# A change to a kernel

A Trainium2 kernel in raw Bass. Each change is traced through the code before it is run; then its result is given, and at the end why.

## The inputs

From the reference program:

~~~python
D_MODEL = 1024
BATCH = 1
SEQ = 256
DEPTH = 1
HEAD_DIM = 64
N_HEADS = D_MODEL // HEAD_DIM
N_HEADS_MOBA = N_HEADS // 2
N_HEADS_DIL = N_HEADS - N_HEADS_MOBA
MOBA_BLOCK = 256
MOBA_TOPK = 3
Q_BLOCK = 128
DILATED_BRANCHES = ((128, 1), (512, 4), (2048, 16))
D_FF = ((8 * D_MODEL // 3 + 255) // 256) * 256
ROPE_THETA = 10000.0
RMS_EPS = 1e-6
NEG_INF = -1e30
ATTN_SCALE = 1.0 / math.sqrt(HEAD_DIM)
kernel_name = "hybrid_moba_dilated_parallel_heads"
_drawn_inputs = setup_inputs
def setup_inputs(seed: int = 0) -> dict:
    key = jax.random.key(seed)
    ks = jax.random.split(key, 12)
    f32 = jnp.float32
    x = jax.random.normal(ks[0], (BATCH, SEQ, D_MODEL), f32)
    attn_norm = 1.0 + 0.02 * jax.random.normal(ks[1], (D_MODEL,), f32)
    w_in = jax.random.normal(ks[2], (D_MODEL, 3 * D_MODEL), f32) * D_MODEL ** -0.5
    moba_out_norm = 1.0 + 0.02 * jax.random.normal(ks[3], (N_HEADS_MOBA * HEAD_DIM,), f32)
    dil_out_norm = 1.0 + 0.02 * jax.random.normal(ks[4], (N_HEADS_DIL * HEAD_DIM,), f32)
    w_out = jax.random.normal(ks[5], (D_MODEL, D_MODEL), f32) * D_MODEL ** -0.5
    ffn_norm = 1.0 + 0.02 * jax.random.normal(ks[6], (D_MODEL,), f32)
    w_gate = jax.random.normal(ks[7], (D_MODEL, D_FF), f32) * D_MODEL ** -0.5
    w_up = jax.random.normal(ks[8], (D_MODEL, D_FF), f32) * D_MODEL ** -0.5
    w_down = jax.random.normal(ks[9], (D_FF, D_MODEL), f32) * D_FF ** -0.5
    final_norm = 1.0 + 0.02 * jax.random.normal(ks[10], (D_MODEL,), f32)
    return {"x": x, "attn_norm": attn_norm, "w_in": w_in,
            "moba_out_norm": moba_out_norm, "dil_out_norm": dil_out_norm,
            "w_out": w_out, "ffn_norm": ffn_norm, "w_gate": w_gate,
            "w_up": w_up, "w_down": w_down, "final_norm": final_norm}
def setup_inputs(seed=0):
    import zlib
    import numpy as np
    out = dict(_drawn_inputs(seed))
    spreads = {}
    factors = {'moba_out_norm': 5.565, 'dil_out_norm': 5.325, 'ffn_norm': 4.907, 'final_norm': 2.935}
    for name, (base, spread) in spreads.items():
        noise = np.random.default_rng([zlib.crc32(name.encode()), seed]).standard_normal(out[name].shape)
        drawn = base * np.exp(spread * noise) if base else spread * noise
        out[name] = __import__('jax').numpy.asarray(drawn.astype(out[name].dtype))
    for name, factor in factors.items():
        out[name] = (out[name] * factor).astype(out[name].dtype)
    return out
~~~

## The kernel

This version passes the check below. Parts that the changes do not touch are left out, as marked.

~~~python
import concourse.bass as bass
from concourse import mybir
from contextlib import ExitStack
SEQ, D_MODEL, HEAD_DIM, D_FF = 256, 1024, 64, 2816
EPS = 1e-6
MEAN_SCALE = D_MODEL ** -0.5
P = 128
SH = SEQ // P
KT = D_MODEL // P
NB = 512
GW = D_MODEL // 2
GH = GW // HEAD_DIM
# ... lines 13 to 15 left out
RING = 12
QUAD = 4
NQ = RING // QUAD
FC = 256
NCH = D_FF // FC
FT = FC // P
# ... lines 22 to 28 left out
FIRST_QUADS = 2
OUT_BLOCKS = KT * D_MODEL // NB
GU_BLOCKS = KT
# ... lines 32 to 38 left out
G_PAIRS = GU_BLOCKS // 2
# ... lines 40 to 43 left out
VALUE_BANK = 7, 6
SCORE_BANKS = (4, 5), (4, 5), (6, 7)
NH = NB // 2
SC_TILES = 6
RAW_B12, RAW_B11, RAW_B21, RAW_B22, RAW_P, RAW_Q, RAW_R, RAW_S = range(8)
H_A11, H_A22, H_A12, H_G, H_E, H_F, H_H = range(7)
X_A21, X_A11, X_A22, X_A12 = range(4)
FORMS_A, FORMS_B = range(RAW_B11, RAW_P + 1), range(RAW_Q, RAW_S + 1)
LAST_FORMED = NCH - 2
# ... lines 53 to 55 left out
PRODUCTS = {1: (H_A11, RAW_B11), 2: (H_A12, RAW_B21), 3: (H_H, RAW_B22), 4: (H_A22, RAW_S),
            5: (H_E, RAW_P), 6: (H_F, RAW_R), 7: (H_G, RAW_Q)}
PRODUCT_BANK = {1: 0, 2: 1, 5: 2, 3: 3, 7: 6, 6: 7, 4: 5}
# ... lines 59 to 67 left out
def chunk_made(c, j):
    return FIRST_LATE + (5, 6, 1, 2)[j] if c == 1 else STEP1_PAIR + (c - 1) * G_PAIRS + j + 1
# ... lines 70 to 72 left out
ROOM = (LANDINGS + SQUARES) * NB + 2 * D_MODEL
DRAW = ROOM - 8 * NB
SQ = 32
JS = P // SQ
# ... lines 77 to 79 left out
G_ATTN, G_MIX, G_FFN, G_END = 0, KT, 2 * KT, 3 * KT
# ... lines 81 to 177 left out
def build(nc, x, first, weights, final_norm, table, out):
# ... lines 179 to 181 left out
    with ctx:
        def sb(name, shape, dt=f32):
            return ctx.enter_context(nc.sbuf_tensor(name, shape, dt))
        def sem(name):
            return ctx.enter_context(nc.semaphore(name))
        front = sb("front", [P, FRONT_W])
        raw = sb("raw", [P, RING, NB])
# ... lines 189 to 194 left out
        h_hi = sb("h_hi", [P, 2, 8, P], f32r)
        h_lo = sb("h_lo", [P, 2, 8, P], f32r)
        xs = sb("xs", [P, SH, D_MODEL])
        rot = sb("rot", [P, 2, SH, GW])
# ... lines 199 to 219 left out
        ssq = sb("ssq", [P, 10])
        ssq2 = sb("ssq2", [P, 10])
        ms = sb("ms", [P, 2])
        msq = sb("msq", [P, 10])
        rstd = sb("rstd", [P, 10])
# ... lines 225 to 230 stand in the diff
        o_sums = rot[:, 1, 1, SEQ:GW].rearrange("p (s t) -> p s t", s=SH)
        hid, silu = rope_a[:].rearrange("p (s f) -> p s f", s=SH), rope_b[:].rearrange("p (s f) -> p s f", s=SH)
        gain_out = vals[:, 0, :, :].rearrange("p s d -> p (s d)")
        h_turned, squares = landed[:, 0, :, :], landed[:, 1, :, :]
        h_sums = room[:, 2 * NB:3 * NB].rearrange("p (x i b) -> p x i b", x=4, b=SQ)
        up = room[:, 3 * NB:4 * NB].rearrange("p (s f) -> p s f", s=SH)
        part_p1, part_u, part_w, part_v = probs[:, 1, :], probs[:, 2, :], probs[:, 3, :], room[:, 4 * NB:5 * NB]
        down_raw = room[:, DRAW:ROOM].rearrange("p (b n) -> p b n", n=NB)
        down_hi = o_hi[:].rearrange("p a s -> p (a s)").rearrange("p (b n) -> p b n", n=NB)
        down_lo = o_lo[:].rearrange("p a s -> p (a s)").rearrange("p (b n) -> p b n", n=NB)
        more_hi = qkT_hi[:].rearrange("p a h s -> p (a h s)").rearrange("p (b n) -> p b n", n=NB)
        more_lo = qkT_lo[:].rearrange("p a h s -> p (a h s)").rearrange("p (b n) -> p b n", n=NB)
        def last_parts(j):
            if j == 0:
                return w_hi[:, 3, :], w_lo[:, 3, :]
# ... lines 246 to 251 stand in the diff
            if c < LAST_FORMED:
                return w_hi[:, 0:QUAD, :], w_lo[:, 0:QUAD, :]
            return more_hi, more_lo
        def gate_up_bank(c, s):
            return bank[GU_FIRST[c][s] if c < 2 else GU_BANK]
        def gate_up_at(c, k, n):
            if c % 2 == 0:
                return tuple(w[:, QUAD + k:QUAD + k + n, :] for w in (w_hi, w_lo))
            if k < QUAD:
                return tuple(w[:, k:k + n, :] for w in (w_hi, w_lo))
            return tuple(w[:, k - QUAD:k - QUAD + n, :] for w in (more_hi, more_lo))
# ... lines 263 to 277 left out
        bank = [ctx.enter_context(nc.psum_tensor(f"bank{i}", [P, NB], f32)) for i in range(8)]
# ... lines 279 to 294 left out
        lo_ready = sem("lo_ready")
# ... lines 296 to 327 left out
        sq_done = sem("sq_done")
        consts_ready = sem("consts_ready")
        msq_step = sem("msq_step")
        rstd_ready = sem("rstd_ready")
        res_done = sem("res_done")
# ... lines 333 to 337 left out
        ht_pe = sem("ht_pe")
        ht_hi = sem("ht_hi")
        ht_lo = sem("ht_lo")
        h_sum = sem("h_sum")
        last_hi = sem("last_hi")
        last_lo = sem("last_lo")
        in_down = sem("in_down")
        w_sum = sem("w_sum")
        down_hi_ready = sem("down_hi_ready")
        down_lo_ready = sem("down_lo_ready")
        down_done = sem("down_done")
        part_done = sem("part_done")
        p1_copied = sem("p1_copied")
        combined = sem("combined")
        combined_pool = sem("combined_pool")
        end_done = sem("end_done")
        ms_end = sem("ms_end")
        gained = sem("gained")
        gained_pool = sem("gained_pool")
        fin_ready = sem("fin_ready")
        fin_dve = sem("fin_dve")
        out_sent = sem("out_sent")
        RSTD_ORDER = ["attn", "o0", "o1", "ffn", "final"]
        rstd_count = {n: i + 1 for i, n in enumerate(RSTD_ORDER)}
# ... lines 362 to 365 left out
        def _(sp):
# ... lines 367 to 384 left out
            for pos in range(1, NQ):
                for h in range(2):
                    sp.wait_ge(lo_ready, 2 * pos + h + 1)
                    pair(NQ + pos, pos, h)
            sp.dma_start(tab[:, C_MASK:C_END], table[:, C_MASK:C_END]).then_inc(in_mask, 16)
            def ring_quad(r, pos):
                for h in range(2):
                    sp.wait_ge(lo_ready, r * (RING // 2) + (2 * pos + h + 1 - RING // 2))
                    pair(r * NQ + pos, pos, h)
            def place_squares(c):
                sp.wait_ge(hid_turned, SH * (c + 1))
                if c == 0:
                    sp.wait_ge(valued, SC_TILES)
                else:
                    sp.wait_ge(ht_lo, 2 * c - 1)
                for i in range(JS):
                    sp.dma_start(h_turned[:, i, :], squares[i * SQ:(i + 1) * SQ, :, :]).then_inc(in_h, 16)
            def gate_up_pair(c, j):
                sp.wait_ge(lo_ready, STEP1_PAIR + (c - 2) * G_PAIRS + j + 1)
                pair((STEP1 + (c - 1) * STEP_BLOCKS) // QUAD + j // 2, j // 2, j % 2)
            def down_blocks(c):
                if c == 0:
# ... lines 407 to 417 stand in the diff
                sp.dma_start(turned_sums[n, :, :].rearrange("c (i a) -> i c a", a=SQ),
                             rsum_squares[:, n, :]).then_inc(out_sums[n], 16)
            def sums_back(n):
                sp.wait_ge(out_sums[n], 16)
                if n < SH:
                    sp.wait_ge(turned, 6)
                else:
                    sp.wait_ge(o_ready, n - 1)
                for r in range(2):
                    sp.dma_start(rsums_turned[64 * r:64 * r + 64, n % 2, :].rearrange("d (p q) -> d p q", q=P),
                                 turned_sums[n, n * GH + r:(n + 1) * GH:2, :].partition_broadcast(64)).then_inc(in_sums[n], 16)
            def item(it):
                kind, n = it
                if kind == "place":
                    sp.wait_ge(p_turned, n + 1)
                    if n >= LANDINGS:
                        sp.wait_ge(valued, (n - LANDINGS) // 2 + 1)
                    for i in range(JS):
                        sp.dma_start(*place(n, i)).then_inc(in_p[n % LANDINGS], 16)
# ... lines 437 to 445 left out
            for h in range(2):
                sp.wait_ge(lo_ready, ring_made(FIRST_LATE - 6 + h))
                pair(STEP1 // QUAD + 1, 2, h)
            for h in range(2):
                sp.wait_ge(lo_ready, ring_made(FIRST_LATE - 4 + h))
                pair(FIRST_LATE // 2, 0, h)
            for h in range(2):
                sp.wait_ge(lo_ready, ring_made(FIRST_LATE - 2 + h))
                pair(STEP1 // QUAD, 1, h)
            down_blocks(0)
            for j in range(G_PAIRS):
                gate_up_pair(2, j)
            place_squares(0)
# ... lines 459 to 466 stand in the diff
                    gate_up_pair(c + 2, 3)
                if c in (4, 5):
                    sp.wait_ge(lo_ready, STEP1_PAIR - 2 + (c - 4) + 1)
                    pair(BLOCKS // QUAD - 1, 2, c - 4)
                if c < NCH - 1:
                    place_squares(c)
            for c in range(1, NCH):
                step(c)
# ... lines 475 to 483 stand in the diff
                return three_products(dst, a_hi, a_lo, w_hi[:, slot, :], w_lo[:, slot, :], first, last)
            def three_products(dst, a_hi, a_lo, w1, w2, first, last):
                pe.matmul(dst, a_hi, w1, start=first, stop=False)
                pe.matmul(dst, a_hi, w2, start=False, stop=False)
                return pe.matmul(dst, a_lo, w1, start=False, stop=last)
            def x_turn(j):
                dst = bank[4 + j]
                for a in range(2):
                    for s in range(SH):
                        kt = 2 * j + a
                        ins = pe.transpose(dst[:, a * SEQ + s * P:a * SEQ + (s + 1) * P],
                                           xs[:, s, kt * P:(kt + 1) * P], ident)
                ins.then_inc(xt_pe, 1)
            def item(it):
# ... lines 498 to 512 left out
                elif kind == "score":
# ... lines 514 to 523 left out
                    for i in range(NB // keys):
                        for r in range(2):
                            head = attention_tile(2 * u + r)[1][i]
                            rows = slice(64 * r, 64 * r + 64)
                            dst = bank[SCORE_BANKS[u][r]][:, i * keys:(i + 1) * keys]
# ... lines 529 to 538 left out
                elif kind == "values":
# ... lines 540 to 551 left out
                    for i in range(NB // keys):
                        for b in range(kb):
                            for r in range(2):
                                T, head = g * SC_TILES + 2 * u + r, attention_tile(2 * u + r)[1][i]
                                x = i * kb + b
                                dst = bank[VALUE_BANK[half]][64 * r:64 * r + 64, head // 2 * P:(head // 2 + 1) * P]
# ... lines 558 to 589 left out
            def qkv_block(i):
# ... lines 591 to 602 left out
                for s in range(SH):
                    cols = slice(s * P, (s + 1) * P)
# ... lines 605 to 607 left out
            def out_block(i, s):
# ... lines 609 to 619 left out
                k, cols = g * 4 + kk, slice(s * P, (s + 1) * P)
# ... lines 621 to 630 left out
            for i in range(QKV_BLOCKS, FFN0, QUAD):
                for h in range(SH * QUAD):
                    out_block(i + h % QUAD, h // QUAD)
# ... lines 634 to 636 left out
            def gate_up(c, k, s):
                cols = slice(s * P, (s + 1) * P)
                w1, w2 = gate_up_at(c, k, 1)
                dst = gate_up_bank(c, s)
                ins = three_products(dst[:], x_hi[:, k, cols], x_lo[:, k, cols], w1[:, 0, :], w2[:, 0, :],
# ... lines 642 to 644 left out
            def gate_up_half(c, s, h):
                for k in range(QUAD * h, QUAD * h + QUAD):
                    if s == 0 and k % 2 == 0:
                        pe.wait_ge(lo_ready, chunk_made(c, k // 2))
                    gate_up(c, k, s)
            def product(c, n, w1, w2):
                h, _ = PRODUCTS[n]
                return three_products(bank[PRODUCT_BANK[n]][:], h_hi[:, c % 2, h, :], h_lo[:, c % 2, h, :], w1, w2,
                                      c == 0, c == NCH - 2 and n not in (2, 3, 4))
            def down_first(c):
                pe.wait_ge(ht_lo, 2 * c + 2)
                for part, order in enumerate(((1, 2), (5, 3))):
                    pe.wait_ge(down_lo_ready, parts_made(c, part))
                    for n in order:
                        at = PRODUCTS[n][1] - FORMS_A[0]
                        ins = product(c, n, down_hi[:, at, :], down_lo[:, at, :])
                ins.then_inc(down_done, 1)
            def down_second(c):
# ... lines 663 to 665 left out
                hi, lo = second_forms_at(c)
                for n in (7, 6, 4):
                    at = PRODUCTS[n][1] - FORMS_B[0]
                    ins = product(c, n, hi[:, at, :], lo[:, at, :])
                ins.then_inc(down_done, 1)
            def turn_last_hidden():
                pe.wait_ge(hid_ready, SH * NCH)
                pe.wait_ge(evacuated, 2 * NCH)
                for t in range(FT):
                    for s in range(SH):
                        ins = pe.transpose(bank[GU_BANK][:, (t * SH + s) * P:(t * SH + s + 1) * P],
                                           hid[:, s, t * P:(t + 1) * P], ident)
                ins.then_inc(ht_pe, 1)
            def last_downs():
# ... lines 680 to 696 stand in the diff
                pe.wait_ge(last_lo, 1)
                def plain(dst, t, s, n, cols, first, last):
                    x = t * SH + s
                    return three_products(dst[:, cols], h_hi[:, 0, x, :], h_lo[:, 0, x, :],
                                          *(part[:, cols] for part in last_parts(2 * t + n)), first, last)
                whole = slice(0, NB)
                for s, n, to in ((0, 0, PRODUCT_BANK[4]), (0, 1, GU_BANK), (1, 0, PRODUCT_BANK[2])):
# ... lines 704 to 709 stand in the diff
                pe.wait_ge(p1_copied, 1)
                pe.wait_ge(combined, 5)
                for t in range(FT):
                    ins = plain(bank[PRODUCT_BANK[1]], t, 1, 1, slice(NH, NB), t == 0, t == FT - 1)
                ins.then_inc(end_done, 1)
            def first_chunk(k, s):
                if s == 0:
                    if k % 2 == 0:
                        pe.wait_ge(lo_ready, ring_made(FFN0 // 2 + k // 2))
                    pe.wait_ge(xt_lo, KT + k + 1)
# ... lines 720 to 723 left out
            for k in range(QUAD):
# ... lines 725 to 729 left out
            for s in range(SH):
                for k in range(QUAD, KT):
# ... lines 732 to 749 left out
        def _(act):
# ... lines 751 to 765 left out
            def ffn_turn(n):
                act.wait_ge(xt_pe, n + 1)
                for a in range(2):
                    k = 2 * n + a
                    act.activation(x_hi[:, k, :], bank[4 + n][:, a * SEQ:(a + 1) * SEQ], ACT.Copy,
                                   scale=gain[:, G_FFN + k:G_FFN + k + 1]).then_inc(xt_hi, 1)
            squared = [0]
            def sum_squares(src, width, dst, scale=1.0):
# ... lines 774 to 776 left out
                act.activation(junk[:, 0:width], src, ACT.Square, scale=scale,
                               accum_out=dst).then_inc(sq_done, 1)
            def first_hi(k):
                act.wait_ge(in_first[x_load[k]], 16)
                act.activation(x_hi[:, k, :], first_x[k], ACT.Copy,
                               scale=gain[:, G_ATTN + k:G_ATTN + k + 1]).then_inc(xt_hi, 1)
# ... lines 783 to 801 left out
            def item(it):
                kind = it[0]
                if kind == "take":
# ... lines 805 to 808 left out
                    for s in range(SH):
                        act.activation(vals[:, g, s, :], bank[2 * (j % 2) + s][:], ACT.Copy,
                                       scale=rstd[:, s:s + 1]).then_inc(v_taken, 1)
# ... lines 812 to 816 left out
                elif kind == "turn":
# ... lines 818 to 822 left out
                    scale = 1.0 if qk_i else HEAD_DIM ** -0.5
                    if s == 0:
                        act.activation(qkT_first[:, qk_i, :, :], src, ACT.Copy, scale=scale).then_inc(qk_first, 1)
                        act.wait_ge(qk_first, 2 * g + qk_i + 1)
                        src, scale = qkT_first[:, qk_i, :, :], 1.0
                    act.activation(qkT_hi[:, qk_i, :, s * P:(s + 1) * P], src, ACT.Copy, scale=scale).then_inc(qk_hi, 1)
                elif kind == "score":
                    _, g, u = it
                    for t in (2 * u, 2 * u + 1):
# ... lines 832 to 834 left out
                        for i, head in enumerate(heads):
                            piece = probs[:, T % 4, i * keys:(i + 1) * keys]
                            ins = act.activation(piece, piece, ACT.Exp, bias=neg_max[:, g, half, head:head + 1],
                                                 scale=-1.0, accum_out=sums[:, g, half, head:head + 1])
# ... lines 839 to 865 left out
            def gate_up_hi(c, j):
                at = chunk_place(c, j)
# ... lines 868 to 878 left out
            def evacuate(c, s):
                if c == 0 and s == 0:
                    act.wait_ge(rstd_ready, rstd_count["ffn"])
# ... lines 882 to 886 left out
                act.activation(silu[:, s, :], src[:, 0:FC], ACT.Silu, scale=rstd[:, 6 + s:7 + s])
                act.activation(up[:, s, :], src[:, FC:2 * FC], ACT.Copy,
                               scale=rstd[:, 6 + s:7 + s]).then_inc(evacuated, 1)
            def hidden_hi(c):
# ... lines 891 to 893 left out
                act.activation(h_hi[:, c % 2, H_A11:H_A12 + 1, :].rearrange("p x (i b) -> p x i b", b=SQ),
                               placed[:, X_A11:X_A12 + 1, :, :], ACT.Copy).then_inc(ht_hi, 1)
            def hidden_sums_hi(c):
                act.wait_ge(h_sum, 3 * c + 3)
                act.activation(h_hi[:, c % 2, H_G:H_H + 1, :].rearrange("p x (i b) -> p x i b", b=SQ),
                               h_sums, ACT.Copy).then_inc(ht_hi, 1)
            def down_first_hi(c, part):
                if part:
                    act.wait_ge(w_sum, 3 * c + 1)
                else:
                    act.wait_ge(in_down, 16 * c + 16)
                if c == 0:
                    act.wait_ge(blk_done, FFN0)
# ... lines 907 to 913 stand in the diff
                if c < LAST_FORMED - 1:
# ... lines 915 to 921 stand in the diff
                if j < 2:
                    act.wait_ge(gu_done, 2 * NCH - 2)
                    act.activation(last_parts(j)[0], raw[:, 8 + j, :], ACT.Copy).then_inc(hi_ready, 1)
                else:
                    act.wait_ge(gu_done, 2 * NCH)
                    act.activation(w_hi[:, QUAD:QUAD + 2, :], raw[:, 10:12, :], ACT.Copy).then_inc(hi_ready, 1)
            def last_hidden_hi():
                act.wait_ge(ht_pe, 1)
                act.activation(h_hi[:, 0, 0:FT * SH, :].rearrange("p x b -> p (x b)"), bank[GU_BANK][:],
                               ACT.Copy).then_inc(last_hi, 1)
# ... lines 932 to 941 left out
            act.dma_start(gain_out, final_norm.partition_broadcast(P)).then_inc(in_gout, 16)
# ... lines 943 to 957 left out
            def step(c):
# ... lines 959 to 983 left out
                if c < NCH - 1:
# ... lines 985 to 989 left out
                    down_second_hi(c - 1)
                    down_first_hi(c - 1, 1)
                evacuate(c, 1)
                if c == NCH - 1:
# ... lines 994 to 1000 stand in the diff
                act.wait_ge(res_done, done)
# ... lines 1002 to 1021 stand in the diff
            dve.memset(rsums[:], 1.0).then_inc(inverted, 1)
            def split_lo(slot, pos, ready):
                dve.wait_ge(hi_ready, ready)
                dve.tensor_tensor(w_lo[:, slot:slot + 2, :], raw[:, 2 * pos:2 * pos + 2, :],
                                  w_hi[:, slot:slot + 2, :].bitcast(f32), ALU.subtract).then_inc(lo_ready, 1)
            def split_pair(p):
                split_lo(2 * p % RING, ring_place(p), ring_made(p))
            def ffn_turn(n):
                dve.wait_ge(xt_hi, KT - 1 + 2 * n + 2)
                for a in range(2):
                    k = 2 * n + a
                    dve.scalar_tensor_tensor(x_lo[:, k, :], bank[4 + n][:, a * SEQ:(a + 1) * SEQ],
                                             gain[:, G_FFN + k:G_FFN + k + 1], x_hi[:, k, :].bitcast(f32),
                                             ALU.mult, ALU.subtract).then_inc(xt_lo, 1)
            def first_lo(k):
# ... lines 1037 to 1039 left out
                dve.scalar_tensor_tensor(x_lo[:, k, :], first_x[k], gain[:, G_ATTN + k:G_ATTN + k + 1],
                                         x_hi[:, k, :].bitcast(f32), ALU.mult, ALU.subtract).then_inc(xt_lo, 1)
# ... lines 1042 to 1075 left out
            def item(it):
# ... lines 1077 to 1085 left out
                elif kind == "turn":
                    _, g, qk_i, s = it
                    at = (slice(None), qk_i, slice(None), slice(s * P, (s + 1) * P))
# ... lines 1089 to 1096 left out
                elif kind == "score":
# ... lines 1098 to 1101 left out
                    for t in (2 * u, 2 * u + 1):
# ... lines 1103 to 1107 left out
                        for i, head in enumerate(heads):
                            ins = dve.tensor_tensor_reduce(
                                out=probs[:, T % 4, i * keys:(i + 1) * keys],
                                in0=bank[SCORE_BANKS[u][t % 2]][:, i * keys:(i + 1) * keys], in1=tab[:, m0:m0 + keys],
                                scale=-1.0, scalar=3.0e38, op0=ALU.add, op1=ALU.min,
                                accum_out=neg_max[:, g, half, head:head + 1])
# ... lines 1114 to 1141 left out
                elif kind == "olo":
                    _, g, s = it
                    dve.wait_ge(ot_hi, g * 2 + s + 1)
                    for k in range(KT // 2):
                        col = G_MIX + 4 * g + k
                        at = (slice(None), g * 4 + k, slice(s * P, (s + 1) * P))
                        ins = dve.scalar_tensor_tensor(o_lo[at], o_sb[:, g, s, k * P:(k + 1) * P], gain[:, col:col + 1],
                                                       o_hi[at].bitcast(f32), ALU.mult, ALU.subtract)
                    ins.then_inc(ot_lo, 1)
                elif kind == "residual":
                    g, n = it[1] // 2, it[1] % 2
                    dve.wait_ge(blk_done, QKV_BLOCKS + 8 * g + 4 * n + 4)
                    for s in range(SH):
# ... lines 1155 to 1157 left out
                        cols = xs[:, s, n * NB:(n + 1) * NB]
# ... lines 1159 to 1164 left out
            def gate_up_lo(c, j):
                at = chunk_place(c, j)
                dve.wait_ge(hi_ready, chunk_made(c, j))
                hi, lo = gate_up_at(c, 2 * j, 2)
# ... lines 1169 to 1174 left out
            def multiply(c, s):
                dve.wait_ge(evacuated, 2 * c + s + 1)
                dve.tensor_tensor(hid[:, s, :], up[:, s, :], silu[:, s, :], ALU.mult).then_inc(hid_ready, 1)
# ... lines 1178 to 1185 left out
            def hidden_sums(c):
                dve.wait_ge(in_h, (c + 1) * 16 * JS)
                dve.tensor_tensor(h_sums[:, 0:2, :, :], placed[:, X_A21, :, :].unsqueeze(1).to_broadcast([P, 2, JS, SQ]),
                                  placed[:, X_A11:X_A22 + 1, :, :], ALU.subtract).then_inc(h_sum, 1)
                dve.wait_ge(h_sum, 3 * c + 1)
                dve.tensor_tensor(h_sums[:, H_F - H_G, :, :], placed[:, X_A11, :, :], h_sums[:, H_E - H_G, :, :],
                                  ALU.subtract).then_inc(h_sum, 1)
                dve.wait_ge(h_sum, 3 * c + 2)
                dve.tensor_tensor(h_sums[:, H_H - H_G, :, :], placed[:, X_A12, :, :], h_sums[:, H_F - H_G, :, :],
                                  ALU.subtract).then_inc(h_sum, 1)
            def hidden_lo(c):
                dve.wait_ge(ht_hi, 2 * c + 1)
                for x, n, src in ((H_A11, 3, placed[:, X_A11:X_A12 + 1, :, :]), (H_G, 4, h_sums)):
                    if x:
                        dve.wait_ge(ht_hi, 2 * c + 2)
                    hi, lo = (h[:, c % 2, x:x + n, :].rearrange("p x (i b) -> p x i b", b=SQ) for h in (h_hi, h_lo))
# ... lines 1202 to 1226 stand in the diff
                if j < 2:
                    hi, lo = last_parts(j)
                    dve.tensor_tensor(lo, raw[:, 8 + j, :], hi.bitcast(f32), ALU.subtract).then_inc(lo_ready, 1)
                else:
                    to = slice(QUAD, QUAD + 2)
                    dve.tensor_tensor(w_lo[:, to, :], raw[:, 10:12, :], w_hi[:, to, :].bitcast(f32),
                                      ALU.subtract).then_inc(lo_ready, 1)
            def last_hidden_lo():
                dve.wait_ge(last_hi, 1)
                hi, lo = (h[:, 0, 0:FT * SH, :].rearrange("p x b -> p (x b)") for h in (h_hi, h_lo))
                dve.tensor_tensor(lo, bank[GU_BANK][:], hi.bitcast(f32), ALU.subtract).then_inc(last_lo, 1)
# ... lines 1238 to 1241 left out
            down_sums(0)
            multiply(0, 0)
# ... lines 1244 to 1268 left out
            def step(c):
# ... lines 1270 to 1277 left out
                if c > 3:
                    hidden_sums(c - 1)
                gate_up_lo(c + 1, 2)
                multiply(c, 0)
                if c == 3:
                    hidden_sums(c - 1)
# ... lines 1284 to 1288 left out
                    down_second_lo(c - 2)
                down_sums(c - 1)
                multiply(c, 1)
                turn_squares(c, 1)
            def last_step(c):
# ... lines 1294 to 1304 stand in the diff
                down_first_lo(c - 1, 1)
                multiply(c, 1)
            for c in range(3, NCH - 1):
                step(c)
            last_step(NCH - 1)
# ... lines 1310 to 1328 stand in the diff
                dve.tensor_tensor(xs[:, s, at], src[:, cols], xs[:, s, at], ALU.add).then_inc(res_done, 1)
            def with_gain(s, n, cols, done):
                at = slice(n * NB + cols.start, n * NB + cols.stop)
                dve.wait_ge(res_done, done)
# ... lines 1333 to 1363 stand in the diff
            pool.memset(neg_half[:], -0.5).then_inc(consts_ready, 1)
            pool.wait_ge(consts_ready, 2)
            pool.wait_ge(in_first[0], 16)
            pool.tensor_copy(gain[:], first_gain).then_inc(in_gain, 1)
            made = [0]
            def link(ins):
                made[0] += 1
                ins.then_inc(msq_step, 1)
                pool.wait_ge(msq_step, made[0])
            def inverse_rms(cols, width, squares):
                pool.wait_ge(sq_done, squares)
                c = slice(*cols)
                link(pool.tensor_scalar(msq[:, c], ssq[:, c], 1.0 / width, EPS, ALU.mult, ALU.add))
                pool.tensor_tensor(rstd[:, c], msq[:, c], neg_half[:, c], ALU.pow).then_inc(rstd_ready, 1)
            def inverse_rms_of_parts(cols, first, second):
                c = slice(*cols)
                pool.wait_ge(sq_done, first)
                link(pool.tensor_scalar(msq[:, c], ssq[:, c], 1.0, EPS, ALU.mult, ALU.add))
                pool.wait_ge(sq_done, second)
                link(pool.tensor_tensor(msq[:, c], msq[:, c], ssq2[:, c], ALU.add))
                pool.tensor_tensor(rstd[:, c], msq[:, c], neg_half[:, c], ALU.pow).then_inc(rstd_ready, 1)
            inverse_rms((0, 2), D_MODEL, 2)
            def add_squares(n):
# ... lines 1387 to 1389 left out
                link(pool.tensor_tensor(o_halves, o_squares[:, 0:SEQ], o_squares[:, SEQ:GW], ALU.add))
                pool.tensor_tensor(o_sums[:, n % 2, :], o_halves[:, 0:P], o_halves[:, P:SEQ],
                                   ALU.add).then_inc(o_added, 1)
            def inverse_rms_of_o(g):
                c = slice(2 + 2 * g, 4 + 2 * g)
                pool.wait_ge(o_msq, g + 1)
                pool.tensor_tensor(rstd[:, c], msq[:, c], neg_half[:, c], ALU.pow).then_inc(rstd_ready, 1)
            for g in range(2):
                add_squares(2 * g)
                add_squares(2 * g + 1)
# ... lines 1400 to 1417 stand in the diff
    from concourse.bass_utils import run_bass_kernel_spmd
    table = np.zeros((P, C_END), np.float32)
    table[:, C_ID:C_ID + P] = np.eye(P)
    table[:, C_KEYS:C_KEYS + P] = np.eye(P).reshape(P, SQ, JS).transpose(0, 2, 1).reshape(P, P)
# ... lines 1422 to 1455 left out
    def gate_up(c):
        cols = np.arange(c * FC, (c + 1) * FC)
        if c < NCH - 1:
            cols = cols.reshape(FT, SQ, JS).transpose(2, 0, 1).reshape(-1)
# ... lines 1460 to 1483 left out
~~~

## The check

Each version is built for the chip and then run in the instruction-level simulator with its race detector on. The run must end, and the outputs must be finite and agree with the reference within bounds. A version can fail by a data race, a semaphore race, a deadlock, NaN or inf, wrong values, a read of memory that it has not written, or a refusal by the build. The simulator fills memory that was never written with NaN and refuses most reads of bytes that still belong to an earlier tile.

## Change 1, to the kernel above

~~~diff
--- before.py
+++ after.py
@@ -225,6 +225,8 @@
         neg_half = sb("neg_half", [P, 10])
         ones = sb("ones", [P, 2])
         normed = rot[:]
+        last_rows = rot[:, 1, :, :].rearrange("p n c -> p (n c)")
+        middle = slice(NH, NB + NH)
         rsums_turned = rot[:, 0, :, :]
         turned_sums = nc.dram_tensor("turned_sums", (2 * SH, SQ, P), f32, kind="Internal")
         o_squares, o_halves = rot[:, 1, 0, :], rot[:, 1, 1, 0:SEQ]
@@ -246,6 +248,8 @@
             if j == 1:
                 return more_hi[:, 3, :], more_lo[:, 3, :]
             return w_hi[:, j + 2, :], w_lo[:, j + 2, :]
+        def forms_of(c):
+            return down_raw if c < LAST_FORMED else raw[:, 0:8, :]
         def second_forms_at(c):
             if c < LAST_FORMED - 1:
                 return down_hi, down_lo
@@ -407,11 +411,13 @@
                     sp.wait_ge(valued, SC_TILES)
                     sp.wait_ge(ot_lo, 2 * SH)
                     sp.wait_ge(o_squared, 2 * SH)
-                else:
+                elif c < LAST_FORMED:
                     sp.wait_ge(down_lo_ready, parts_made(c - 1, 1))
                     sp.wait_ge(w_sum, 3 * c)
+                else:
+                    sp.wait_ge(lo_ready, chunk_made(NCH - 1, 1))
                 q = (STEP1 + c * STEP_BLOCKS + GU_BLOCKS) // QUAD
-                sp.dma_start(down_raw[:, 0:QUAD, :].rearrange("p b n -> p (b n)"),
+                sp.dma_start(forms_of(c)[:, 0:QUAD, :].rearrange("p b n -> p (b n)"),
                              weights[q - FIRST_QUADS, :, :]).then_inc(in_down, 16)
             def sums_out(n):
                 sp.wait_ge(rsum_ready, n + 1)
@@ -459,8 +465,10 @@
             def step(c):
                 if c + 2 < NCH:
                     gate_up_pair(c + 2, 0)
-                if c > 1:
+                if 1 < c <= LAST_FORMED:
                     down_blocks(c - 1)
+                if c == LAST_FORMED:
+                    down_blocks(c)
                 if c + 2 < NCH:
                     gate_up_pair(c + 2, 1)
                     gate_up_pair(c + 2, 2)
@@ -475,9 +483,10 @@
             for n in range(2):
                 sp.wait_ge(fin_ready, n + 1)
                 sp.dma_start(out[0, 0:P, n * NB:(n + 1) * NB], normed[:, 0, n, :]).then_inc(out_sent, 16)
-            sp.wait_ge(fin_dve, 2)
-            sp.dma_start(out[0, P:2 * P, NB:2 * NB], normed[:, 1, 1, :]).then_inc(out_sent, 16)
-            sp.wait_ge(out_sent, 16 * 2 * SH)
+            for n, cols in enumerate((slice(NB + NH, 2 * NB), slice(0, NH))):
+                sp.wait_ge(fin_dve, n + 1)
+                sp.dma_start(out[0, P:2 * P, cols], last_rows[:, cols]).then_inc(out_sent, 16)
+            sp.wait_ge(out_sent, 16 * 5)
         @block.tensor
         def _(pe):
             def three_pass(dst, a_hi, a_lo, slot, first, last):
@@ -680,17 +689,25 @@
                 c = LAST_FORMED
                 pe.wait_ge(down_lo_ready, parts_made(c, 2))
                 pe.wait_ge(ht_lo, 2 * c + 2)
+                def early(n):
+                    at = PRODUCTS[n][1] - FORMS_A[0]
+                    return product(c, n, down_hi[:, at, :], down_lo[:, at, :])
+                early(1).then_inc(part_done, 1)
                 for n in (6, 7):
                     at = PRODUCTS[n][1] - FORMS_B[0]
                     product(c, n, more_hi[:, at, :], more_lo[:, at, :]).then_inc(part_done, 1)
                 pe.wait_ge(down_lo_ready, parts_made(c, 1))
-                for n in (1, 5):
-                    at = PRODUCTS[n][1] - FORMS_A[0]
-                    product(c, n, down_hi[:, at, :], down_lo[:, at, :]).then_inc(part_done, 1)
+                early(5).then_inc(part_done, 1)
                 turn_last_hidden()
-                for n in (2, 3):
-                    at = PRODUCTS[n][1] - FORMS_A[0]
-                    product(c, n, down_hi[:, at, :], down_lo[:, at, :])
+                early(2)
+                at = PRODUCTS[3][1] - FORMS_A[0]
+                unit, dst = H_H, bank[PRODUCT_BANK[3]]
+                pe.matmul(dst[:], h_hi[:, c % 2, unit, :], down_hi[:, at, :], start=False, stop=False)
+                pe.matmul(dst[:], h_hi[:, c % 2, unit, :], down_lo[:, at, :], start=False, stop=False)
+                for cols in (slice(0, NH), slice(NH, NB)):
+                    ins = pe.matmul(dst[:, cols], h_lo[:, c % 2, unit, :], down_hi[:, at, cols], start=False,
+                                    stop=cols.start == NH)
+                ins.then_inc(part_done, 1)
                 at = PRODUCTS[4][1] - FORMS_B[0]
                 product(c, 4, more_hi[:, at, :], more_lo[:, at, :])
                 pe.wait_ge(lo_ready, STEP1_PAIR + (NCH - 1) * G_PAIRS + 3)
@@ -704,6 +721,7 @@
                     for t in range(FT):
                         ins = plain(bank[to], t, s, n, whole, to == GU_BANK and t == 0, t == FT - 1)
                     ins.then_inc(end_done, 1)
+                pe.wait_ge(res_done, 9)
                 for t in range(FT):
                     ins = plain(bank[PRODUCT_BANK[3]], t, 1, 1, slice(0, NH), False, t == FT - 1)
                 ins.then_inc(end_done, 1)
@@ -907,7 +925,7 @@
                 else:
                     act.wait_ge(down_done, 2 * c if c < LAST_FORMED else 2 * c - 1)
                 at = FORMS_A[2 * part]
-                act.activation(down_hi[:, 2 * part:2 * part + 2, :], down_raw[:, at:at + 2, :],
+                act.activation(down_hi[:, 2 * part:2 * part + 2, :], forms_of(c)[:, at:at + 2, :],
                                ACT.Copy).then_inc(down_hi_ready, 1)
             def down_second_hi(c):
                 act.wait_ge(w_sum, 3 * c + 3)
@@ -915,7 +933,7 @@
                     act.wait_ge(down_done, 2 * c + 1)
                 else:
                     act.wait_ge(gu_done, 2 * NCH - 2)
-                act.activation(second_forms_at(c)[0][:, 0:len(FORMS_B), :], down_raw[:, FORMS_B[0]:FORMS_B[-1] + 1, :],
+                act.activation(second_forms_at(c)[0][:, 0:len(FORMS_B), :], forms_of(c)[:, FORMS_B[0]:FORMS_B[-1] + 1, :],
                                ACT.Copy).then_inc(down_hi_ready, 1)
             def last_down_hi(j):
                 act.wait_ge(raw_full[G_PAIRS + j // 2], ring_loads(FFN0 // 2 + 2 + j // 2) + 16)
@@ -994,7 +1012,7 @@
                     last_down_hi(2)
             for c in range(3, NCH):
                 step(c)
-            act.wait_ge(part_done, 3)
+            act.wait_ge(part_done, 1)
             act.activation(part_p1, bank[PRODUCT_BANK[1]][:], ACT.Copy).then_inc(p1_copied, 1)
             last_hidden_hi()
             def end_squares(s, cols, dst, done):
@@ -1002,20 +1020,21 @@
                 sum_squares(xs[:, s, cols], cols.stop - cols.start, dst[:, 8 + s:9 + s], MEAN_SCALE)
             def finish(n):
                 act.wait_ge(rstd_ready, rstd_count["final"])
-                act.wait_ge(gained_pool, n + 1)
+                act.wait_ge(gained, n + 1)
                 act.activation(normed[:, 0, n, :], normed[:, 0, n, :], ACT.Copy,
                                scale=rstd[:, 8:9]).then_inc(fin_ready, 1)
-            end_squares(0, slice(0, NB), ssq, 9)
-            end_squares(0, slice(NB, 2 * NB), ssq2, 10)
-            end_squares(1, slice(0, NB), ssq, 11)
-            end_squares(1, slice(NB, NB + NH), ssq2, 12)
+            end_squares(0, slice(0, NB), ssq, 10)
+            end_squares(0, slice(NB, 2 * NB), ssq2, 11)
+            end_squares(1, slice(0, NB), ssq, 12)
+            end_squares(1, slice(NB, NB + NH), ssq2, 13)
             finish(0)
             finish(1)
-            act.wait_ge(gained, 2)
+            act.wait_ge(gained_pool, 1)
+            act.wait_ge(gained, 3)
             act.wait_ge(rstd_ready, rstd_count["final"] + 1)
-            act.activation(normed[:, 1, 0, :], normed[:, 1, 0, :], ACT.Copy, scale=rstd[:, 9:10]).then_inc(fin_ready, 1)
+            act.activation(last_rows[:, middle], last_rows[:, middle], ACT.Copy, scale=rstd[:, 9:10]).then_inc(fin_ready, 1)
             act.wait_ge(fin_ready, 3)
-            act.dma_start(out[0, P:2 * P, 0:NB], normed[:, 1, 0, :]).then_inc(out_sent, 16)
+            act.dma_start(out[0, P:2 * P, middle], last_rows[:, middle]).then_inc(out_sent, 16)
         @block.vector
         def _(dve):
             dve.memset(warm[:], 0.0).then_inc(warm_ready, 1)
@@ -1202,25 +1221,26 @@
                     dve.tensor_tensor(lo, src, hi.bitcast(f32), ALU.subtract).then_inc(ht_lo, 1)
             def down_sums(c):
                 dve.wait_ge(in_down, 16 * c + 16)
-                if c:
+                if c == LAST_FORMED:
+                    dve.wait_ge(lo_ready, chunk_made(NCH - 1, G_PAIRS - 1))
+                elif c:
                     dve.wait_ge(down_lo_ready, parts_made(c - 1, 2))
-                dve.tensor_tensor(down_raw[:, RAW_P:RAW_Q + 1, :], down_raw[:, RAW_B11:RAW_B22 + 1:2, :],
-                                  down_raw[:, RAW_B12, :].unsqueeze(1).to_broadcast([P, 2, NB]), ALU.add).then_inc(w_sum, 1)
+                b = forms_of(c)
+                dve.tensor_tensor(b[:, RAW_P:RAW_Q + 1, :], b[:, RAW_B11:RAW_B22 + 1:2, :],
+                                  b[:, RAW_B12, :].unsqueeze(1).to_broadcast([P, 2, NB]), ALU.add).then_inc(w_sum, 1)
                 dve.wait_ge(w_sum, 3 * c + 1)
-                dve.tensor_tensor(down_raw[:, RAW_R, :], down_raw[:, RAW_P, :], down_raw[:, RAW_B22, :],
-                                  ALU.add).then_inc(w_sum, 1)
+                dve.tensor_tensor(b[:, RAW_R, :], b[:, RAW_P, :], b[:, RAW_B22, :], ALU.add).then_inc(w_sum, 1)
                 dve.wait_ge(w_sum, 3 * c + 2)
-                dve.tensor_tensor(down_raw[:, RAW_S, :], down_raw[:, RAW_R, :], down_raw[:, RAW_B21, :],
-                                  ALU.add).then_inc(w_sum, 1)
+                dve.tensor_tensor(b[:, RAW_S, :], b[:, RAW_R, :], b[:, RAW_B21, :], ALU.add).then_inc(w_sum, 1)
             def down_first_lo(c, part):
                 dve.wait_ge(down_hi_ready, parts_made(c, part))
                 at, to = FORMS_A[2 * part], slice(2 * part, 2 * part + 2)
-                dve.tensor_tensor(down_lo[:, to, :], down_raw[:, at:at + 2, :], down_hi[:, to, :].bitcast(f32),
+                dve.tensor_tensor(down_lo[:, to, :], forms_of(c)[:, at:at + 2, :], down_hi[:, to, :].bitcast(f32),
                                   ALU.subtract).then_inc(down_lo_ready, 1)
             def down_second_lo(c):
                 dve.wait_ge(down_hi_ready, parts_made(c, 2))
                 hi, lo = second_forms_at(c)
-                dve.tensor_tensor(lo[:, 0:len(FORMS_B), :], down_raw[:, FORMS_B[0]:FORMS_B[-1] + 1, :],
+                dve.tensor_tensor(lo[:, 0:len(FORMS_B), :], forms_of(c)[:, FORMS_B[0]:FORMS_B[-1] + 1, :],
                                   hi[:, 0:len(FORMS_B), :].bitcast(f32), ALU.subtract).then_inc(down_lo_ready, 1)
             def last_down_lo(j):
                 dve.wait_ge(hi_ready, STEP1_PAIR + (NCH - 1) * G_PAIRS + j + 1)
@@ -1294,11 +1314,11 @@
                 last_down_lo(0)
                 down_first_lo(c - 2, 0)
                 down_first_lo(c - 2, 1)
+                down_sums(c - 1)
+                hidden_sums(c - 1)
+                multiply(c, 0)
                 down_second_lo(c - 2)
-                hidden_sums(c - 1)
                 last_down_lo(1)
-                multiply(c, 0)
-                down_sums(c - 1)
                 hidden_lo(c - 1)
                 down_first_lo(c - 1, 0)
                 down_second_lo(c - 1)
@@ -1310,19 +1330,19 @@
             last_down_lo(2)
             p1, p5, p6, p7 = (bank[PRODUCT_BANK[n]][:] for n in (1, 5, 6, 7))
             c11, c22 = xs[:, 1, 0:NB], xs[:, 0, NB:2 * NB]
+            dve.wait_ge(p1_copied, 1)
             dve.wait_ge(part_done, 2)
-            dve.tensor_tensor(c22, p7, c22, ALU.add).then_inc(combined, 1)
-            dve.wait_ge(p1_copied, 1)
             dve.tensor_tensor(part_u, p6, part_p1, ALU.subtract).then_inc(combined, 1)
-            dve.wait_ge(combined, 2)
+            dve.wait_ge(combined, 1)
+            dve.wait_ge(part_done, 3)
             dve.tensor_tensor(part_w, p7, part_u, ALU.add).then_inc(combined, 1)
-            last_hidden_lo()
             dve.wait_ge(part_done, 4)
             dve.tensor_tensor(part_v, p5, part_u, ALU.add).then_inc(combined, 1)
+            dve.tensor_tensor(c22, p7, c22, ALU.add).then_inc(combined, 1)
+            last_hidden_lo()
             dve.tensor_tensor(c11, p1, c11, ALU.add).then_inc(combined, 1)
             dve.wait_ge(combined, 4)
             dve.tensor_tensor(c22, c22, part_v, ALU.add).then_inc(combined, 1)
-            dve.wait_ge(combined, 6)
             def add_end(s, n, cols, done, src):
                 at = slice(n * NB + cols.start, n * NB + cols.stop)
                 dve.wait_ge(end_done, done)
@@ -1333,31 +1353,29 @@
                 dve.tensor_tensor(normed[:, s, n, cols], xs[:, s, at], gain_out[:, at], ALU.mult).then_inc(gained, 1)
             full, left, right = slice(0, NB), slice(0, NH), slice(NH, NB)
             dve.wait_ge(in_gout, 16)
-            dve.wait_ge(combined_pool, 1)
+            dve.wait_ge(combined_pool, 2)
+            dve.wait_ge(part_done, 5)
+            dve.tensor_tensor(xs[:, 1, NB + NH:2 * NB], bank[PRODUCT_BANK[3]][:, right], xs[:, 1, NB + NH:2 * NB],
+                              ALU.add).then_inc(res_done, 1)
             add_end(0, 0, full, 1, bank[PRODUCT_BANK[4]])
+            with_gain(0, 0, full, 10)
+            dve.wait_ge(combined, 6)
             add_end(0, 1, full, 2, bank[GU_BANK])
+            with_gain(0, 1, full, 11)
             add_end(1, 0, full, 3, bank[PRODUCT_BANK[2]])
-            dve.wait_ge(combined_pool, 2)
             add_end(1, 1, left, 4, bank[PRODUCT_BANK[3]])
-            add_end(1, 1, right, 4, bank[PRODUCT_BANK[3]])
-            with_gain(1, 1, left, 12)
-            dve.wait_ge(sq_done, 10)
-            dve.tensor_scalar(ms[:, 0:1], ssq[:, 9:10], ssq2[:, 9:10], EPS, ALU.add, ALU.add).then_inc(ms_end, 1)
-            dve.wait_ge(res_done, 13)
+            dve.wait_ge(res_done, 9)
             add_end(1, 1, right, 5, bank[PRODUCT_BANK[1]])
             last = xs[:, 1, NB + NH:2 * NB]
             dve.wait_ge(res_done, 14)
-            dve.wait_ge(ms_end, 1)
             dve.tensor_tensor_reduce(out=normed[:, 1, 1, right], in0=last, in1=last, scale=1.0 / D_MODEL,
-                                     scalar=ms[:, 0:1], op0=ALU.mult, op1=ALU.add,
-                                     accum_out=ms[:, 1:2]).then_inc(ms_end, 1)
-            with_gain(1, 0, full, 11)
+                                     scalar=EPS, op0=ALU.mult, op1=ALU.add, accum_out=ms[:, 1:2]).then_inc(ms_end, 1)
+            with_gain(1, 1, left, 13)
             dve.wait_ge(rstd_ready, rstd_count["final"] + 1)
             dve.scalar_tensor_tensor(normed[:, 1, 1, right], last, rstd[:, 9:10], gain_out[:, NB + NH:2 * NB],
                                      ALU.mult, ALU.mult).then_inc(fin_dve, 1)
-            dve.wait_ge(gained, 1)
-            dve.tensor_scalar(normed[:, 1, 1, left], normed[:, 1, 1, left], rstd[:, 9:10], None,
-                              ALU.mult).then_inc(fin_dve, 1)
+            dve.scalar_tensor_tensor(normed[:, 1, 0, left], xs[:, 1, 0:NH], rstd[:, 9:10], gain_out[:, 0:NH],
+                                     ALU.mult, ALU.mult).then_inc(fin_dve, 1)
         @block.gpsimd
         def _(pool):
             pool.memset(ones[:], 1.0).then_inc(consts_ready, 1)
@@ -1400,18 +1418,19 @@
                 inverse_rms_of_o(g)
             inverse_rms_of_parts((6, 8), 4, 6)
             c21, c12 = xs[:, 0, 0:NB], xs[:, 1, NB:2 * NB]
+            pool.wait_ge(combined, 2)
+            pool.tensor_tensor(c21, c21, part_w, ALU.subtract).then_inc(combined_pool, 1)
             pool.wait_ge(combined, 3)
-            pool.tensor_tensor(c21, c21, part_w, ALU.subtract).then_inc(combined_pool, 1)
-            pool.wait_ge(combined, 4)
             pool.tensor_tensor(c12, c12, part_v, ALU.add).then_inc(combined_pool, 1)
+            inverse_rms_of_parts((8, 9), 7, 8)
             pool.wait_ge(in_gout, 16)
-            for n in range(2):
-                pool.wait_ge(res_done, 9 + n)
-                at = slice(n * NB, (n + 1) * NB)
-                pool.tensor_tensor(normed[:, 0, n, :], xs[:, 0, at], gain_out[:, at], ALU.mult).then_inc(gained_pool, 1)
-            inverse_rms_of_parts((8, 9), 7, 8)
-            pool.wait_ge(ms_end, 2)
-            pool.tensor_tensor(rstd[:, 9:10], ms[:, 1:2], neg_half[:, 9:10], ALU.pow).then_inc(rstd_ready, 1)
+            pool.wait_ge(res_done, 12)
+            pool.tensor_tensor(normed[:, 1, 0, NH:NB], xs[:, 1, NH:NB], gain_out[:, NH:NB], ALU.mult).then_inc(gained_pool, 1)
+            pool.wait_ge(sq_done, 10)
+            link(pool.tensor_tensor(msq[:, 9:10], ssq[:, 9:10], ssq2[:, 9:10], ALU.add))
+            pool.wait_ge(ms_end, 1)
+            link(pool.tensor_tensor(msq[:, 9:10], msq[:, 9:10], ms[:, 1:2], ALU.add))
+            pool.tensor_tensor(rstd[:, 9:10], msq[:, 9:10], neg_half[:, 9:10], ALU.pow).then_inc(rstd_ready, 1)
 def kernel(**inputs):
     import numpy as np
     import concourse.bacc as bacc
~~~

### Trace

1. Hunks in order.
 - Names: `last_rows` (flat view of `rot[:, 1]`) and `middle` = 256:768.
 - `forms_of(c)`: `down_raw` for c < 9, `raw[:, 0:8, :]` for c = 9.
 - SP `down_blocks`: chunk 9 waits on `lo_ready` instead of `down_lo_ready` and `w_sum`; the destination is `forms_of(c)`; the semaphore stays `in_down`.
 - SP `step`: `down_blocks(9)` moves from step 10 to step 9, directly behind `down_blocks(8)`.
 - SP output: five stores on `out_sent`.
 - PE: product 1 moves first; product 3's last pass is split by columns; `part_done` goes to 5; new wait `res_done` 9.
 - ACT: sources become `forms_of(c)`; `part_done` 1; `res_done` counts 10 to 13; `finish` uses `gained`; the last copy covers `middle`.
 - DVE: `down_sums` gets new waits and source; `last_step` and the tail are reordered.
 - Pool: `combined` 2 and 3; gain for a quarter of row block 1; the final sum goes through `msq[:, 9:10]`.

2. Ring bytes of chunk 9. NCH = 11, G_PAIRS = 4, LAST_FORMED = 9. Gate/up pairs use `pair(..., j // 2, j % 2)`, so positions 0 and 1, raw slots 0..7. The DMA fills slots 0..3 after `sp.wait_ge(lo_ready, chunk_made(NCH - 1, 1))`. Is anyone still reading slots 0..3? The lo subtraction of pair 1 follows its hi copy by `hi_ready`, so both readers are done. `down_sums(9)` writes slots 4..7 after `chunk_made(NCH - 1, G_PAIRS - 1)`, pair 3. The last blocks sit in slots 8..11 (`raw[:, 8 + j, :]`, `raw[:, 10:12, :]`). Closed.

3. `in_down`. Each load adds 16: chunk 8 brings 128 to 144, chunk 9 brings 144 to 160. `down_sums(8)` and `down_first_hi(8, 0)` wait for 16*8+16 = 144. Before the change, `down_blocks(9)` waited for `parts_made(8, 1)`. That count needs `down_first_hi(8, 0)`, hence a met wait for 144, so the loads never overlapped. For a middle chunk, say c = 5, `parts_made(4, 1)` still does that.

4. Does the new wait order load 8's completion before load 9's issue? In SP step 9 the sequence is: wait `parts_made(7, 1)`, wait `w_sum` 24, load 8; wait `lo_ready` at `chunk_made(10, 1)`, load 9. The question is whether `gate_up_lo(10, 1)` lies behind any met wait on `in_down` 144.
 - DVE: `down_sums(8)` stands at the end of `step(9)`, after `gate_up_lo(c + 1, 2)`. The `chunk_made(10, 1)` count is one below `chunk_made(10, 2)`, so it is reached earlier. DVE gives no order.
 - ACT: the place of `down_first_hi(8, 0)` among the gate/up copies is left out. Its own waits narrow it. After the wait for 144 it also waits for `down_done` 2*8 = 16, which needs PE's `down_second(7)`.

5. When can `down_second(7)` run? It needs chunk 7's second lo parts. `down_second_hi(7)` waits for `w_sum` 24, made by `down_sums(7)` at the end of DVE step 8. `last_step` has only `down_second_lo(8)` and `down_second_lo(9)`. The printed `down_second_lo(c - 2)` of step 9 therefore makes chunk 7's, after `gate_up_lo(10, 2)`. If ACT placed `down_first_hi(8, 0)` before the hi copy of pair 1 of chunk 10, then that copy would need `down_done` 16, which needs `down_second_lo(7)`, which follows `gate_up_lo(10, 2)` on DVE, which needs the later copies. That cycle would have hung the passing kernel too, since this part is unchanged. So ACT's met wait for 144 comes after the hi copy of pair 1, and `lo_ready` reaches `chunk_made(10, 1)` without anyone having seen load 8 complete.

6. Consequence. Load 9 may be in flight with load 8, both adding to `in_down`. The Trainium skill's DMA page says a DMA's engines increment the semaphore one by one as each finishes, that completion is not FIFO per issuing engine, and that two DMAs in flight on one semaphore let a wait pass before the first has landed. `dve.wait_ge(in_down, 144)` can thus be met by parts of load 9 while part of `down_raw[:, 0:4]` for chunk 8 is missing. Being on one SP queue does not repair this. Other shared semaphores, for example `in_h` and `out_sent`, are waited on only at the total of all loads issued so far; `in_down` 144 is not that once load 9 can be in flight.

7. Chunk 9's products. `early(1)` follows `parts_made(9, 2)`; `down_first_lo(9, 0)` precedes that in `last_step`, so its B11 parts exist. `part_done`: product 1 → 1, product 6 → 2, product 7 → 3, product 5 → 4, product 3 → 5. ACT copies bank 0 at 1; DVE reads p6 at 2, p7 at 3, p5 at 4. Matches.

8. `combined`: u 1, w 2, v 3, c22 with p7 4, c11 5, c22 with v 6. Pool takes w at 2 and v at 3. PE overwrites bank 0 at 5, after c11 has read p1, and after `p1_copied`. The second c22 add waits for 4. Closed.

9. Bank 3. DVE reads the right half at `part_done` 5 and makes `res_done` 9. PE writes the left half only after `pe.wait_ge(res_done, 9)`; DVE reads it at `end_done` 4. PE and DVE never overlap there; product 4 goes to bank 5. The right half's last matmul has stop true; the left half's later ones have start false.

10. Tail counts. `res_done`: 9 right half, 10 (0,0), 11 (0,1), 12 (1,0), 13 (1,1) left, 14 right. ACT squares wait for 10, 11, 12, 13; `with_gain` for 10, 11, 13; Pool for 12. `gained` reaches 3, as ACT waits. The square total of row block 1 is `ssq` + `ssq2` + `ms`, with EPS added once by `scalar=EPS`; Pool links each `msq` step. Output columns 0:256, 256:768 and 768:1024 cover row block 1; stores are 2 + 2 + 1 = 5.

11. Deadlock check around SP. `down_blocks(9)` now stands before `place_squares(9)`. Its wait needs chunk 10's first two pairs, whose loads were issued in step 8, and `place_squares(8)` is also already issued. No cycle appears.

12. Weighing. Steps 2, 7, 8, 10 and 11 close. An open fault is `in_down`: the moved load 9 is not ordered behind the waits for load 8, so the 144 wait has two possible sources of increments. It would be met at `down_sums(8)` or `down_first_hi(8, 0)`, before any value is compared; stale `down_raw` bytes would be only its consequence. The forecast is a semaphore race, with some doubt left because ACT's exact order was deduced, not printed.

Verdict before the run: it fails with a semaphore race (chance of passing: 17 in 100).

### Result

The version failed with a semaphore race.

~~~text
SemaphoreRace: DVE (I-3346) waits for semaphore $181 in_down >= 144, which can be met by SP (I-362) (incremented it to 144) and also by SP (I-364) (incremented it to 160): on hardware the wait may pass after either.
~~~

## Why change 1 failed

Another version passed the same check. Against the failing version (the hunks that bear on the fault; 4 others are left out):

~~~diff
--- before.py
+++ after.py
@@ -346,6 +346,7 @@
         last_hi = sem("last_hi")
         last_lo = sem("last_lo")
         in_down = sem("in_down")
+        in_down_last = sem("in_down_last")
         w_sum = sem("w_sum")
         down_hi_ready = sem("down_hi_ready")
         down_lo_ready = sem("down_lo_ready")
@@ -418,7 +419,7 @@
                     sp.wait_ge(lo_ready, chunk_made(NCH - 1, 1))
                 q = (STEP1 + c * STEP_BLOCKS + GU_BLOCKS) // QUAD
                 sp.dma_start(forms_of(c)[:, 0:QUAD, :].rearrange("p b n -> p (b n)"),
-                             weights[q - FIRST_QUADS, :, :]).then_inc(in_down, 16)
+                             weights[q - FIRST_QUADS, :, :]).then_inc(in_down if c < LAST_FORMED else in_down_last, 16)
             def sums_out(n):
                 sp.wait_ge(rsum_ready, n + 1)
                 sp.dma_start(turned_sums[n, :, :].rearrange("c (i a) -> i c a", a=SQ),
@@ -919,7 +912,7 @@
                 if part:
                     act.wait_ge(w_sum, 3 * c + 1)
                 else:
-                    act.wait_ge(in_down, 16 * c + 16)
+                    act.wait_ge(*((in_down, 16 * c + 16) if c < LAST_FORMED else (in_down_last, 16)))
                 if c == 0:
                     act.wait_ge(blk_done, FFN0)
                 else:
@@ -1220,7 +1213,7 @@
                     hi, lo = (h[:, c % 2, x:x + n, :].rearrange("p x (i b) -> p x i b", b=SQ) for h in (h_hi, h_lo))
                     dve.tensor_tensor(lo, src, hi.bitcast(f32), ALU.subtract).then_inc(ht_lo, 1)
             def down_sums(c):
-                dve.wait_ge(in_down, 16 * c + 16)
+                dve.wait_ge(*((in_down, 16 * c + 16) if c < LAST_FORMED else (in_down_last, 16)))
                 if c == LAST_FORMED:
                     dve.wait_ge(lo_ready, chunk_made(NCH - 1, G_PAIRS - 1))
                 elif c:
~~~

The message's wait, `in_down >= 144`, is `16 * c + 16` for c = 8, likely `down_sums(8)` on DVE. In step 9 SP issues `down_blocks(8)` (to 144) and directly behind it `down_blocks(c)` for chunk 9 (to 160). Before the change, chunk 9's load first waited for `parts_made(c - 1, 1)`. That count needs the 144 wait met, and this protected it. The new branch waits only for `lo_ready` at `chunk_made(NCH - 1, 1)`. `gate_up_lo(10, 1)` comes before `down_sums(8)` in DVE order and does not need load 8, so SP's I-364 can be in flight beside I-362.

The rule is in the message (either increment may meet the wait) and in the Trainium skill's DMA page. Up to 16 engines each add 1 as they finish, completion is not FIFO per issuer, and a later DMA's early completions can fill an earlier DMA's count. A chip would be harmed: DVE could sum stale `down_raw` blocks. This was not run on one.

The repair gives chunk 9 its own `in_down_last`, used in the DMA and in both waits. That cures the race: earlier loads on `in_down` keep the `parts_made` wait between them. The checker is not merely silenced.

The trace in hindsight. The forecast was right. Steps 3 to 6 decided it: load 8 ends at 144, load 9 at 160, and the new `lo_ready` wait does not depend on the 144 wait. One label in step 1 is false, with no effect on the forecast: SP issues four of the five `out_sent` stores and ACT issues the fifth, as step 10's count allows. Step 5 deduced the place of ACT's `down_first_hi(8, 0)` from a cycle because those lines are left out; the message names a DVE wait and does not print ACT's order, but it fits the deduction, since an ACT wait for 144 before the hi copy of pair 1 would have put load 9 behind load 8's completion. Step 7 rests on the unprinted body of `parts_made`, and step 6's remark about other shared semaphores names only `in_h` and `out_sent`. The result settles the doubt in step 12, but not the checks in steps 8 to 11; the passing version also differs in 4 hunks that are not shown, so its pass does not settle them either.

To carry over. When a DMA is moved earlier by swapping its wait, check that the new wait still implies that the previous load's increments of the same semaphore have all arrived, or that every wait on its count has been met. If it implies neither, give the moved load its own semaphore.
